# A change to a kernel

A Trainium2 kernel in Tile. Each change is traced through the code before it is run; then its result is given, and at the end why.

## The inputs

From the reference program:

~~~python
D_MODEL = 1024
BATCH = 1
SEQ = 2048
DEPTH = 1
DEC_BATCH = 8
DEC_SEQ = 16
PAST_LEN = 128
CHUNK = 64
GDN_HEADS = 4
GDN_HEAD_DIM = 128
GDN_WIDTH = GDN_HEADS * GDN_HEAD_DIM
SC_WIDTH = D_MODEL - GDN_WIDTH
GDN_CONV = 4
SC_CONV = 3
D_FF = -(-8 * D_MODEL // (3 * 256)) * 256
EPS = 1e-6
OFF_QKV = 3 * GDN_WIDTH
OFF_Z = OFF_QKV + GDN_WIDTH
OFF_B = OFF_Z + GDN_HEADS
OFF_A = OFF_B + GDN_HEADS
OFF_SB = OFF_A + SC_WIDTH
OFF_SC = OFF_SB + SC_WIDTH
IN_DIM = OFF_SC + SC_WIDTH
kernel_name = 'hybrid_gdn_shortconv_stream_step'
_drawn_inputs = setup_inputs
def setup_inputs(seed: int = 0) -> dict:
    key = jax.random.key(seed)
    ks = jax.random.split(key, 24)
    f32 = jnp.float32
    def nrm(k, shape, scale):
        return jax.random.normal(k, shape, f32) * scale
    def gain(k, shape):
        return 1.0 + 0.02 * jax.random.normal(k, shape, f32)
    dt = jnp.exp(jax.random.uniform(ks[9], (DEPTH, GDN_HEADS), f32, np.log(1e-3), np.log(1e-1)))
    return {
        'x_prompt': nrm(ks[0], (BATCH, SEQ, D_MODEL), 1.0),
        'x_sample': nrm(ks[1], (DEC_BATCH, DEC_SEQ, D_MODEL), 1.0),
        'cache_gdn_conv': nrm(ks[2], (DEPTH, DEC_BATCH, GDN_CONV - 1, 3 * GDN_WIDTH), 1.0),
        'state_gdn': nrm(ks[3], (DEPTH, DEC_BATCH, GDN_HEADS, GDN_HEAD_DIM, GDN_HEAD_DIM), 0.05),
        'cache_sc_conv': nrm(ks[4], (DEPTH, DEC_BATCH, SC_CONV - 1, SC_WIDTH), 1.0),
        'norm_mix_pre': gain(ks[5], (DEPTH, D_MODEL)),
        'w_in': nrm(ks[6], (DEPTH, D_MODEL, IN_DIM), D_MODEL ** -0.5),
        'conv_qkv_w': nrm(ks[7], (DEPTH, GDN_CONV, 3 * GDN_WIDTH), GDN_CONV ** -0.5),
        'a_log': jnp.log(jax.random.uniform(ks[8], (DEPTH, GDN_HEADS), f32, 1.0, 16.0)),
        'dt_bias': dt + jnp.log(-jnp.expm1(-dt)),
        'gdn_norm_w': gain(ks[10], (DEPTH, GDN_HEAD_DIM)),
        'conv_sc_w': nrm(ks[11], (DEPTH, SC_CONV, SC_WIDTH), SC_CONV ** -0.5),
        'w_o': nrm(ks[12], (DEPTH, D_MODEL, D_MODEL), D_MODEL ** -0.5),
        'norm_mix_post': gain(ks[13], (DEPTH, D_MODEL)),
        'norm_ffn_pre': gain(ks[14], (DEPTH, D_MODEL)),
        'w_gate': nrm(ks[15], (DEPTH, D_MODEL, D_FF), D_MODEL ** -0.5),
        'w_up': nrm(ks[16], (DEPTH, D_MODEL, D_FF), D_MODEL ** -0.5),
        'w_down': nrm(ks[17], (DEPTH, D_FF, D_MODEL), D_FF ** -0.5),
        'norm_ffn_post': gain(ks[18], (DEPTH, D_MODEL)),
    }
def setup_inputs(seed=0):
    import zlib
    import numpy as np
    out = dict(_drawn_inputs(seed))
    spreads = {}
    factors = {'gdn_norm_w': 5.744, 'norm_mix_post': 3.327, 'norm_ffn_pre': 3.429, 'norm_ffn_post': 5.037}
    for name, (base, spread) in spreads.items():
        noise = np.random.default_rng([zlib.crc32(name.encode()), seed]).standard_normal(out[name].shape)
        drawn = base * np.exp(spread * noise) if base else spread * noise
        out[name] = __import__('jax').numpy.asarray(drawn.astype(out[name].dtype))
    for name, factor in factors.items():
        out[name] = (out[name] * factor).astype(out[name].dtype)
    return out
~~~

## The kernel

This version passes the check below. Parts that the changes do not touch are left out, as marked.

~~~python
from contextlib import ExitStack
import numpy as np
import concourse.bass as bass
import concourse.tile as tile
from concourse import mybir
from concourse._compat import with_exitstack
F32 = mybir.dt.float32
F32R = mybir.dt.float32r
BF16 = mybir.dt.bfloat16
AF = mybir.ActivationFunctionType
ALU = mybir.AluOpType
PSUM = bass.MemoryType.PSUM
DRAM = bass.MemoryType.DRAM
P = 128
D = 1024
KD = D // P
H = 4
DFF = 2816
NF = DFF // P
NT = 17
SAMPLE = 16
NS = 8
LS = 16
EPS = 1e-6
NEG = -1.0e30
GROUPS = [[0, 1, 2], [3, 4, 5, 6], [7, 8, 9, 10], [11, 12, 16], [13, 14, 15]]
PLACE = {t: (gi, i) for gi, g in enumerate(GROUPS) for i, t in enumerate(g)}
MAXT = max(len(g) for g in GROUPS)
W1 = MAXT * P
WF = max(W1, 2 * P + NS * (LS + 3))
RAWG = -1
AX = mybir.AxisListType
# ... lines 33 to 40 stand in the diff
NPD, NPT, NPG = 3, 2, 2
NR, NKV, NACC = 3, 2, 3
XKB = 4
NHX = 2
NWB = 12
NDA = 6
NDR = 4
NWE = 4
NSP = 2
NDQ = 12
NDW = 21
FGROUPS = [list(range(0, 6)), list(range(6, 12)), list(range(12, 17))]
FPLACE = {t: (gi, i) for gi, g in enumerate(FGROUPS) for i, t in enumerate(g)}
FCHUNKS = [range(0, 4), range(4, 8), range(8, 12), range(12, 16), range(16, 22)]
FCH = {f: (ch, kk) for ch, c in enumerate(FCHUNKS) for kk, f in enumerate(c)}
CONSTS = {"ident": (0, 128), "ones": (128, 256), "tri_p": (256, 384), "tri_s": (384, 512),
          "blk_s": (512, 640), "smask": (640, 648), "neg_p": (648, 776), "neg_s": (776, 904)}
NCONST = 1416
def shape_constants():
    c = np.zeros((P, NCONST), np.float32)
    i = np.arange(P)
    c[:, 0:128] = np.eye(P)
    c[:, 128:256] = 1.0
    c[:, 256:384] = i[:, None] <= i[None, :]
    same = (i[:, None] // LS) == (i[None, :] // LS)
    c[:, 384:512] = same & (i[:, None] <= i[None, :])
    c[:, 512:640] = same
    c[:, 648:776] = np.where(c[:, 256:384] > 0, 0.0, NEG)
    c[:, 776:904] = np.where(c[:, 384:512] > 0, 0.0, NEG)
    c[:, 640:648] = (i[:, None] // LS) == np.arange(NS)[None, :]
    e = np.arange(512)[None, :]
    c[:, 904:1416] = e // 16 == 2 * (e % 16) + i[:, None] // 16 % 2
    return c
@with_exitstack
def kernel_body(
    ctx: ExitStack,
    tc: tile.TileContext,
    x,
    xT,
    xs0,
    w_in,
    w_ba,
    w_o,
    w_gu,
    w_dn,
    conv_w,
    sc_w,
    cache_c,
    cache_s,
    state,
    vecs,
    rows_,
    gates,
    gsc,
    consts,
    y,
    conv_p,
    sc_p,
    state_p,
    conv_s,
    sc_s,
    state_s,
):
    nc = tc.nc
    V, A, G, T = nc.vector, nc.scalar, nc.gpsimd, nc.tensor
# ... lines 106 to 115 left out
    x2d = [dram.tile([P, D], F32, name=f"x2d{t}") for t in range(NT)]
# ... lines 117 to 130 left out
    def rstd(small, ss, n, scale, eps, tag):
        m = small.tile([P, n], F32, tag=tag[0] + "m", name=tag + "m")
        V.tensor_scalar(out=m, in0=ss, scalar1=scale, scalar2=eps, op0=ALU.mult, op1=ALU.add)
        r = small.tile([P, n], F32, tag=tag + "r", name=tag + "r")
        G.tensor_tensor(out=r, in0=m, in1=neghalf[:, :n], op=ALU.pow)
        return r
# ... lines 137 to 140 left out
    ps_o, ps_a = ExitStack(), ExitStack()
    ps_p = ctx.enter_context(ExitStack())
    with ExitStack() as ph:
# ... lines 144 to 147 left out
        small = ph.enter_context(tc.tile_pool(name="small", bufs=2))
# ... lines 149 to 162 left out
        inner = ph.enter_context(ExitStack())
# ... lines 164 to 167 left out
        cp = inner.enter_context(tc.tile_pool(name="cp", bufs=2))
# ... lines 169 to 184 left out
        def split(xk, k, c, hi, lo):
# ... lines 186 to 188 left out
            V.scalar_tensor_tensor(l[:, :c], xk[:, :c], g_pre[:, k:k + 1],
                                   h[:, :c].bitcast(F32), op0=ALU.mult, op1=ALU.subtract)
            hi.append(h)
            lo.append(l)
        def x_rows_load(tiles, i, nx):
            if not i:
                nx["ss"] = small.tile([P, 2 * MAXT], F32, tag="xss", name="xss")
            nx["xt"] = []
            for q in range(2):
                xt = cp.tile([P, W1], F32, tag="x", name="xt")
                with tc.issue_after(wloads[-1].ins):
                    nc.sync.dma_start(out=xt, in_=x[tiles[i], :, q * 512:(q + 1) * 512])
                nx["xt"].append(xt)
        def x_rows(i, nx):
            for q, xt in enumerate(nx["xt"]):
                acc = nx["ss"][:, q * MAXT + i:q * MAXT + i + 1]
                with tc.issue_after(mark["A"].ins):
                    A.activation(xt, xt, AF.Square, accum_out=acc)
        def x_spread(tiles, nx):
            n = len(tiles)
            ss = nx["ss"]
            V.tensor_add(ss[:, :n], ss[:, :n], ss[:, MAXT:MAXT + n])
            nx["rb"] = spread(rstd(small, ss[:, :n], n, 1.0 / D, EPS, "x"), n)
            nx["hi"], nx["lo"], nx["xk"] = [], [], []
        def x_load(tiles, k, nx):
            c, (gi, _) = len(tiles) * P, PLACE[tiles[0]]
            xk = xbuf() if k < KD - 2 else cp.tile([P, W1], F32, tag="x", name="xt")
            o = sum(len(g) for g in GROUPS[:gi]) * P
            with tc.issue_after(wloads[-1].ins):
                nc.sync.dma_start(out=xk[:, :c], in_=xT[k, :, o:o + c])
            nx["xk"].append(xk)
        def x_norm(tiles, k, nx):
            c, xk = len(tiles) * P, nx["xk"][k]
            with tc.issue_after(mark["V"].ins):
# ... lines 223 to 227 left out
        def weights(j, gi):
# ... lines 229 to 231 left out
            if not (gi <= late or (gi == RAWG and j % 2)):
                wloads.append(nc.sync.dma_start(out=w2.bitcast(F32), in_=wsplit[j]))
                while stores:
                    stores.pop()()
# ... lines 236 to 243 left out
            wloads.append(wload)
            while stores:
                stores.pop()()
            if gi == late:
                stores.append(lambda: nc.sync.dma_start(out=wsplit[j], in_=w2.bitcast(F32)))
# ... lines 249 to 251 left out
        def fetch():
            if order:
                j, gi = order.pop(0)
                pending.append((j, *weights(j, gi)))
# ... lines 256 to 260 left out
        def taps(acc, raw, w, n):
            for d in range(n - 1):
                r = V.scalar_tensor_tensor(acc, raw(d), w[:, d:d + 1], acc, op0=ALU.mult, op1=ALU.add)
# ... lines 264 to 271 left out
        def conv_qkv(tiles, ci, ps, dst, rb):
# ... lines 273 to 276 left out
            acc = cp.tile([P, WF], F32, tag="acc", name="acc", bufs=NACC)
# ... lines 278 to 288 left out
            if rb is None and npr == n:
                A.activation(acc[:, :f], ps[:, :f], AF.Copy, scale=w[:, 3:4])
            else:
                A.activation(acc[:, :f], R[:, 3:3 + f], AF.Copy, scale=w[:, 3:4])
            mark["V"] = taps(acc[:, :f], lambda d: R[:, d:d + f], w, 4)
            mark["A"] = A.activation(dst[:, :pc], acc[:, :pc], AF.Silu)
            if npr < n:
                A.activation(sl(dst[:, pc:c]), segments(acc, pc, 0, 3 + LS)[:, :, 3:], AF.Silu)
# ... lines 297 to 301 left out
        def sumsq(ps, n, ss, h):
            sq = cp.tile([P, W1], F32, tag="cs", name="sq")
            A.activation(sq[:, :n * P], ps[:, :n * P], AF.Square)
            V.tensor_reduce(out=ss[:, :4 * n].rearrange("p (t h) -> p h t", h=H)[:, h], in_=sq[:, :n * P].rearrange("p (t d) -> p t d", d=P),
                            axis=AX.X, op=ALU.add)
        def sm(nm, w=4 * MAXT):
            return small.tile([P, w], F32, tag=nm, name=nm)
        def finish_block(j, ps, g):
            tiles, n, rb = g["tiles"], g["n"], g["rb"]
            c = n * P
            pc = g["npr"] * P
            kind, h = BLOCKS[j]
            if kind == "k":
                o = gp.tile([P, W1], F32, tag="kT", name="kT", bufs=H)
                conv_qkv(tiles, 4 + h, ps, o, rb)
                g["kT"].append(o)
# ... lines 318 to 322 left out
            if kind == "q":
                o = gp.tile([P, W1], F32, tag="qT", name="qT", bufs=H)
                conv_qkv(tiles, h, ps, o, rb)
                g["qT"].append(o)
# ... lines 327 to 352 left out
            if kind == "H":
                cs = g["cs"]
                g["acc"] = acc = cp.tile([P, WF], F32, tag="acc", name="acc", bufs=NACC)
# ... lines 356 to 366 left out
                mark["A"] = A.activation(acc[:, :f], u[:, 2:2 + f], AF.Copy, scale=w[:, 2:3])
                mark["V"] = taps(acc[:, :f], lambda d: u[:, d:d + f], w, 3)
            if kind == "B":
                acc = g["acc"]
                last = h == 3 and g["gi"] + 1 == len(GROUPS)
                yo = wk.tile([P, W1], F32, tag="ye", name="yo") if last else cp.tile([P, W1], F32, tag="cs", name="yo")
                V.tensor_mul(yo[:, :pc], acc[:, :pc], ps[:, :pc])
                if pc < c:
                    V.tensor_mul(v(yo), segments(acc, pc, 0, 2 + LS)[:, :, 2:], v(ps))
                if rb is not None:
                    V.tensor_mul(yo[:, :c], yo[:, :c], rb[:, :c])
                if last:
                    last_stores.append((mixs[g["gi"]][:, h, :], yo[:, :c]))
# ... lines 380 to 395 left out
        def gate_rates(g):
# ... lines 397 to 408 left out
            V.scalar_tensor_tensor(ab[:, :m], yv[:, :m], -1.0, yv[:, :m], op0=ALU.mult, op1=ALU.max)
# ... lines 410 to 412 left out
            V.scalar_tensor_tensor(cr[:, :m], u[:, :m], -1.0, e[:, :m], op0=ALU.add, op1=ALU.subtract)
# ... lines 414 to 422 left out
        def gate_sums(g):
# ... lines 424 to 440 left out
            with tc.issue_after(A.activation(tl[:, :m], tl[:, :m], AF.Exp).ins):
# ... lines 442 to 458 left out
            grow = dram.tile([4 * MAXT, P], F32, name=f"grow{g['gi']}")
# ... lines 460 to 462 left out
        def decay_mask(g):
            dt, nG = g["dt"], g["nG"]
            with tc.issue_after(mark["V"].ins):
                for i, t in enumerate(g["tiles"]):
                    for h in range(H):
                        V.scalar_tensor_tensor(dt[:, i, h, :], dt[:, i, h, :], nG[:, 4 * i + h:4 * i + h + 1],
                                               neg_s if t == SAMPLE else neg_p, op0=ALU.add, op1=ALU.add)
# ... lines 470 to 473 left out
        def key_norms(g):
            m = 4 * g["n"]
            ssk, c2, rt = g["ssk"], sm("c2"), sm("rt")
            V.tensor_scalar_add(ssk[:, :m], ssk[:, :m], EPS)
# ... lines 478 to 525 left out
        def level_a(g):
# ... lines 527 to 531 left out
            for i in range(npr):
                for h in range(H):
                    q = (4 * i + h) * 32
                    for b in (0, 64):
                        r1, r2 = slice(b, b + 32), slice(b + 32, b + 64)
                        T.matmul(ps[r2, q:q + 32], AU[r1, i, h, r2], td[r1, i, h, :], start=True, stop=True)
# ... lines 538 to 544 left out
        def level_b(g):
            npr, ud, xs = g["npr"], g["ud"], g["xs"]
            ps = bank()
            for i in range(npr):
                for h in range(H):
                    q = (4 * i + h) * 32
                    for b in (0, 64):
                        r1, r2 = slice(b, b + 32), slice(b + 32, b + 64)
                        T.matmul(ps[r2, q:q + 32], ud[r2, i, h, :], xs[r2, i, h, 0:32], start=True, stop=True)
                        T.matmul(ps[r1, q:q + 32], xs[r2, i, h, 0:32], ud[r2, i, h, :], start=True, stop=True)
            p4 = lambda r: ps[r, 0:128 * npr].rearrange("p (t h c) -> p t h c", t=npr, h=H)
            for b in (0, 64):
                r1, r2 = slice(b, b + 32), slice(b + 32, b + 64)
                V.tensor_scalar_mul(U[r1, :npr, :, r2], p4(r1), -1.0)
                if b == 0:
                    V.tensor_scalar_mul(AU[r2, :npr, :, r1], p4(r2), -1.0)
# ... lines 561 to 583 left out
        def out_norm(g, i, o):
            sso = small.tile([P, H], F32, tag="sso", name="sso")
            for h in range(H):
                A.activation(junko, o[:, h, :], AF.Square, accum_out=sso[:, h:h + 1])
            e = small.tile([P, H], F32, tag="sqe", name="sqe")
            V.tensor_scalar(out=e, in0=g["ssq"][:, 4 * i:4 * i + 4], scalar1=EPS, scalar2=P * P * EPS, op0=ALU.add, op1=ALU.mult)
            V.tensor_add(e, e, sso)
            f = rstd(small, e, H, 1.0 / P, 0.0, "of")
            for h in range(H):
                A.activation(o[:, h], o[:, h], AF.Copy, scale=f[:, h:h + 1])
        def out_turn(g, i, o):
# ... lines 595 to 598 left out
            V.scalar_tensor_tensor(ot, h4(ps), g_hd, g["sz"][:, :, i * P:(i + 1) * P], op0=ALU.mult, op1=ALU.mult)
            if i + 1 < g["npr"] or g["gi"] + 1 < len(GROUPS):
                nc.scalar.dma_start(out=mixo[g["tiles"][i]], in_=ot)
            else:
                last_stores.append((mixo[g["tiles"][i]], ot))
# ... lines 604 to 608 left out
        def chunk(g, i):
# ... lines 610 to 615 left out
            for h in range(H):
                q = 4 * i + h
                V.scalar_tensor_tensor(r[:, h], ps[:, h * P:(h + 1) * P], g["neG"][:, q:q + 1], g["vt"][:, h, i],
                                       op0=ALU.mult, op1=ALU.add)
# ... lines 620 to 637 left out
            for h in range(H):
                V.scalar_tensor_tensor(Sn[:, h, :], S[:, h, :], g["eL"][:, 4 * i + h:4 * i + h + 1],
                                       ps[:, h * P:(h + 1) * P], op0=ALU.mult, op1=ALU.add)
# ... lines 641 to 650 left out
        def sample_start(g, i):
# ... lines 652 to 656 left out
            G.tensor_tensor(out=kl, in0=g["kt"][:, :, i, :], in1=bc(g["tl"][:, 4 * i:4 * i + 4]), op=ALU.mult)
# ... lines 658 to 660 left out
        def sample_head(g, i, h):
# ... lines 662 to 674 left out
            V.scalar_tensor_tensor(r[:, h, :], ps[:, :P], smp["neG"][:, h:h + 1], g["vt"][:, h, i, :],
                                   op0=ALU.mult, op1=ALU.add)
# ... lines 677 to 704 left out
        def plan(g, nx, events):
            gi, n, npr = g["gi"], g["n"], g["npr"]
            def at(t, f, *a):
                events.setdefault(t, []).append(lambda: f(*a))
# ... lines 709 to 713 left out
            rates, sums, decay, mask, norms, pairs, load, store, levels, chunks = PLAN[n if gi else 0]
# ... lines 715 to 755 left out
            else:
                at(64, ahead, g)
        def ahead(g):
# ... lines 759 to 771 left out
        region = ph.enter_context(ExitStack())
        region.enter_context(tc.manual_schedule(engines={mybir.EngineType.PE}))
        tiles = GROUPS[0]
# ... lines 775 to 779 left out
        for k in range(KD):
            raw = (U if k < 4 else AU)[:, k % 4].rearrange("p h c -> p (h c)")[:, :c]
            nc.sync.dma_start(out=raw, in_=xs0[k])
            raws.append(raw)
# ... lines 784 to 787 left out
        for k, raw in enumerate(raws):
# ... lines 789 to 793 left out
            else:
                A.activation(sq[:, :c], raw, AF.Square)
                sqs.append(sq)
# ... lines 797 to 800 left out
            matmuls(firsts[q], pending[q][1:], hi, lo, c, range(KD))
        psn = tbank()
        for k, sq in enumerate(sqs):
            for i in range(n):
                T.matmul(psn[:, 2 * i:2 * i + 1], sq[:, i * P:(i + 1) * P], ones[:, 0:1], start=(k == 0 and i == 0),
                         stop=(k == 3 and i == n - 1), skip_group_check=True)
        rx = rstd(small, psn[:, :2 * n].rearrange("p (t c) -> p t c", c=2)[:, :, 0], n, 1.0 / D, EPS, "x")
        started = mark["hi"].ins
        inputs = ExitStack()
        inputs.enter_context(tc.issue_after(started))
        late()
        cw = gp.tile([P, 12, 4], F32, name="cw")
        scw = gp.tile([P, 4, 3], F32, name="scw")
        nc.scalar.dma_start(out=cw, in_=conv_w)
        nc.scalar.dma_start(out=scw, in_=sc_w)
        cch = gp.tile([P, 12, NS, 3], F32, name="cch")
        sch = gp.tile([P, 4, NS, 2], F32, name="sch")
        nc.scalar.dma_start(out=cch, in_=cache_c)
        nc.scalar.dma_start(out=sch, in_=cache_s)
        hist = gp.tile([P, 12, 3], F32, name="hist")
        shist = gp.tile([P, 4, 2], F32, name="shist")
        G.memset(hist, 0.0)
        G.memset(shist, 0.0)
        al = gp.tile([P, 4], F32, name="al")
        nega = gp.tile([P, 4], F32, name="nega")
        nc.scalar.dma_start(out=al, in_=gates[0].partition_broadcast(P))
        A.activation(nega, al, AF.Exp)
        V.tensor_scalar_mul(nega, nega, -1.0)
        gsct = gp.tile([16, 1], F32, name="gsct")
        nc.scalar.dma_start(out=gsct, in_=gsc)
        gbia = gp.tile([16, 1], F32, name="gbia")
        V.memset(gbia, 0.0)
        nc.scalar.dma_start(out=gbia[4:8, :], in_=gates[1].unsqueeze(1))
        wba_r = gp.tile([P, KD, 8], F32, name="wba_r")
        nc.scalar.dma_start(out=wba_r, in_=w_ba)
        inputs.close()
        wba = gp.tile([P, KD, 16], F32R, name="wba")
        A.copy(wba[:, :, 0:8], wba_r)
        V.tensor_sub(wba[:, :, 8:16], wba_r, wba[:, :, 0:8].bitcast(F32))
        gps = gate_matmuls(hi, lo, n)
        rb = spread(rx, n)
        rb2 = small.tile([P, W1], F32, tag="rb2", name="rb2", bufs=1)
        V.tensor_mul(rb2[:, :c], rb[:, :c], rb[:, :c])
        G.memset(U, 0.0)
        events = {}
        for gi, tiles in enumerate(GROUPS):
            g = new_group(gi, hi, lo, rb)
            if gi == 0:
                g["rb2"] = rb2
            nx = {} if gi + 1 < len(GROUPS) else None
            plan(g, nx, events)
            c = len(tiles) * P
            for slot, j in enumerate(SEQS[gi > 0]):
                jj, *w = pending.pop(0)
                assert jj == j
                early = gi == 0 and slot < NPD
                ps = firsts[slot] if early else psd.tile([P, 512], F32, tag="d", name="dbank")
                for s, ks in enumerate((range(0, 3), range(3, 6), range(6, 8))):
                    if not early:
                        matmuls(ps, w, hi, lo, c, ks)
# ... lines 861 to 867 stand in the diff
                            gate_products(g, gps)
                    for f in events.pop(3 * slot + s, ()):
                        f()
            if nx is not None:
                next_rows(gi + 1, nx)
                hi, lo, rb = nx["hi"], nx["lo"], None
            events = {t - 3 * len(BLOCKS): f for t, f in events.items()}
            if SAMPLE in tiles:
                nc.scalar.dma_start(out=conv_s, in_=cch)
                nc.scalar.dma_start(out=sc_s, in_=sch)
        for t in sorted(events):
            for f in events[t]:
                f()
        region.close()
        nc.scalar.dma_start(out=state_p, in_=now["S"])
        nc.scalar.dma_start(out=conv_p, in_=hist)
        nc.scalar.dma_start(out=sc_p, in_=shist)
        inner.close()
        op = ps_o.enter_context(tc.tile_pool(name="op", bufs=1, reuse_waits="tile", side="right"))
        oa = ps_a.enter_context(tc.tile_pool(name="oa", bufs=1, reuse_waits="tile", side="right"))
        pft = ps_p.enter_context(tc.tile_pool(name="pft", bufs=3, space=PSUM, reuse_waits="tile"))
        gpost = op.tile([P, D], F32, name="gpost")
        ojunk = op.tile([P, 512], BF16, name="ojunk")
        spare = [op.tile([P, D], F32, tag="hx", name="hx"), op.tile([P, KD, P], F32, tag="ht", name="ht"),
                 oa.tile([P, KD, P], F32, tag="mr", name="mr")]
        wo = {k: [oa.tile([P, D], F32R, name=f"{nm}{k}") for nm in ("woh", "wol")] for k in reversed(range(KD))}
        woh, wol = ([wo[k][q] for k in range(KD)] for q in range(2))
        ready_m = []
        def mix_split(v):
            mh = oa.tile([P, KD // 2, P], F32R, tag="mh", name="mh", bufs=3)
            ml = oa.tile([P, KD // 2, P], F32R, tag="ml", name="ml", bufs=3)
            A.copy(mh, v)
            V.tensor_sub(ml, v, mh.bitcast(F32))
            return mh, ml
        for k in range(KD):
            wh, wl = wo[k]
            if k < len(early_w):
                for q, v in enumerate(early_w[k]):
                    a, b = (h4(w[:, 512 * q:512 * q + 512]) for w in (wh, wl))
                    A.copy(a, v)
                    V.tensor_sub(b, v, a.bitcast(F32))
            else:
                wr = op.tile([P, D], F32, tag="xo", name="wor", bufs=2)
                nc.sync.dma_start(out=wr, in_=w_o[k])
                A.copy(wh, wr)
                V.tensor_sub(wl, wr, wh.bitcast(F32))
            if k < 2:
                ready_m.append(mix_split(early_m[k]))
# ... lines 916 to 922 stand in the diff
                nc.sync.dma_start(out=mr[0], in_=mixo[t])
                gi, i = PLACE[t]
# ... lines 925 to 930 stand in the diff
                for j in range(4):
                    k = 4 * kh + j
                    for ci, (m_, w_) in enumerate(((mh, woh), (mh, wol), (ml, woh))):
                        for n in range(2):
                            T.matmul(pss[n], m_[:, j, :], w_[k][:, n * 512:(n + 1) * 512],
                                     start=(k == 0 and ci == 0), stop=(k == KD - 1 and ci == 2))
            ss = op.tile([P, 4], F32, tag="oss", name="oss", bufs=2)
            for n in range(2):
                A.activation(ojunk, pss[n], AF.Square, accum_out=ss[:, n:n + 1])
            V.tensor_add(ss[:, 0:1], ss[:, 0:1], ss[:, 1:2])
            r = rstd(op, ss[:, 0:1], 1, 1.0 / D, EPS, "ox")
            for n in range(2):
                c = slice(n * 512, (n + 1) * 512)
                V.scalar_tensor_tensor(pss[n], pss[n], r, gpost[:, c], op0=ALU.mult, op1=ALU.mult)
                V.tensor_add(xt[:, c], xt[:, c], pss[n])
            nc.scalar.dma_start(out=x2d[t], in_=xt)
            for n in range(2):
                A.activation(ojunk, xt[:, n * 512:(n + 1) * 512], AF.Square, accum_out=ss[:, 2 + n:3 + n])
            V.tensor_add(ss[:, 2:3], ss[:, 2:3], ss[:, 3:4])
            r = rstd(op, ss[:, 2:3], 1, 1.0 / D, EPS, "oy")
            hx = op.tile([P, D], F32, tag="hx", name="hx") if t else spare[0]
            V.tensor_scalar_mul(hx, xt, r)
            ht = op.tile([P, KD, P], F32, tag="ht", name="ht") if t else spare[1]
            for n in range(2):
                ps = pft.tile([P, 512], F32, tag="t", name="ftbank")
                for q in range(4):
                    k = 4 * n + q
                    T.transpose(ps[:, q * P:(q + 1) * P], hx[:, k * P:(k + 1) * P], ident)
                V.tensor_mul(ht[:, 4 * n:4 * n + 4, :], ps.rearrange("p (k c) -> p k c", k=4),
                             g_ffn[:, 4 * n:4 * n + 4].unsqueeze(2).broadcast_to([P, 4, P]))
            gi, i = FPLACE[t]
            nc.scalar.dma_start(out=hTd[gi][:, :, i * P:(i + 1) * P], in_=ht)
        for t in range(O_SPLIT):
            o_tile(t)
    nbank = [0]
    def fbank():
        i = nbank[0] % 8
        nbank[0] += 1
        pool, tag = (psd, "d") if i < NPD else (pst, "t") if i < NPD + NPT else (pft, "t")
        return pool.tile([P, 512], F32, tag=tag, name="fbank")
    dring, dprep, cast, wl = {}, [], [], []
    def down_chunk(ch):
        c = len(FCHUNKS[ch]) // 2
        def load(q):
            r = []
            for f in (FCHUNKS[ch][2 * q], FCHUNKS[ch][2 * q + 1]):
                t = dr.tile([P, D], F32, tag="dr", name="dr", bufs=4)
                with tc.issue_after(wl[0].ins) if not dring else ExitStack():
                    nc.sync.dma_start(out=t, in_=w_dn[f])
                r += [t[:, :512], t[:, 512:]]
            return r
        def part(i, q):
            b11, b12, b21, b22 = raw[q]
            if i == 1:
                V.tensor_sub(b11, b12, b11)
            elif i == 2:
                V.tensor_sub(b12, b22, b12)
            elif i == 3:
                V.tensor_sub(b11, b22, b11)
            elif i == 5:
                V.tensor_sub(b11, b11, b21)
            v = (b11, b11, b12, b11, b21, b11, b22)[i]
            n = len(dring)
            m = n % NDW
            pool, b = (dr, NDR) if m < NDR else (da, NDQ) if m < NDR + NDQ else (dn, NDW - NDR - NDQ)
            w = pool.tile([P, 2, 512], F32R, tag="dw", name="dw", bufs=b)
            with tc.issue_after(cast[0].ins) if cast else ExitStack():
                A.copy(w[:, 0], v)
            e = V if n % 3 == 2 else G
            e.tensor_tensor(out=w[:, 1], in0=v, in1=w[:, 0].bitcast(F32), op=ALU.subtract)
            dring[ch, i, q] = w
        raw = {}
        for lo in range(0, c, 2):
            qs = range(lo, min(lo + 2, c))
            for q in qs:
                raw[q] = load(q)
                yield
            for i in range(7):
                for q in qs:
                    part(i, q)
                    yield
    def prep_step(n):
        for _ in range(n):
            if dprep:
                try:
                    next(dprep[0])
                except StopIteration:
                    dprep.pop(0)
    dorder = range(len(FCHUNKS))
    late = ctx.enter_context(ExitStack())
    KH = KD // 2
    PARTS = ("B11", "T3", "T1", "T2", "B21", "T4", "B22")
    HW = max(len(g) for g in FGROUPS) * P // 2
    with ExitStack() as ph:
        fp = ph.enter_context(tc.tile_pool(name="fp", bufs=1, reuse_waits="tile"))
        def ffn_load(gi, fs):
            hw = len(FGROUPS[gi]) * P // 2
# ... lines 1028 to 1034 left out
        def ffn_sums(gi, hs, fs):
            hw = len(FGROUPS[gi]) * P // 2
            t3, t2 = [], []
            for k in range(KH):
                b11, b12, b21, b22 = blocks(gi, hs, k)
                t3.append(fs.tile([P, HW], F32, tag="t3", name="ft3", bufs=KH)[:, :hw])
                V.tensor_sub(t3[k], b22, b12)
                V.tensor_sub(b12, b12, b11)
                if gi:
                    t2.append(fs.tile([P, HW], F32, tag="t2", name="ft2", bufs=KH)[:, :hw])
                    V.tensor_sub(t2[k], b22, b12)
                else:
                    t2.append(b12)
            return t3, t2
        def ffn_prep(gi, hs, sums):
# ... lines 1050 to 1052 left out
            for nm in PARTS:
                for k in range(KH):
# ... lines 1055 to 1065 left out
                    X[nm][0].append(h)
                    X[nm][1].append(l)
                yield X
        with tc.tile_pool(name="fs", bufs=1, reuse_waits="tile") as fs:
            hs = list(ffn_load(0, fs))
            prep = ffn_prep(0, hs, ffn_sums(0, hs, fs))
            for t in range(O_SPLIT, O_SPLIT + len(PARTS)):
                hid = next(prep)
                o_tile(t)
# ... lines 1075 to 1080 left out
        def gu_weights(gi, f):
            pool = fb if (gi * NF + f) % 2 else fe
            rg = pool.tile([P, D], F32, tag="rg", name="rg")
            ru = pool.tile([P, D], F32, tag="ru", name="ru")
# ... lines 1085 to 1113 left out
        def ffetch(n=7):
            if n == 7 and not forder:
                return
            if not fpend or len(fpend[-1][2]) == 7:
                gi, f = forder.pop(0)
                fpend.append((gi, f, [], gu_weights(gi, f)))
            for _ in range(n):
                fpend[-1][2].append(next(fpend[-1][3]))
# ... lines 1122 to 1138 left out
        for t in range(O_SPLIT + len(PARTS), NT):
            if t == NT - 1:
                ffetch(NWE)
            o_tile(t)
# ... lines 1143 to 1145 left out
        side = ExitStack()
        fd = side.enter_context(tc.tile_pool(name="fd", bufs=1, reuse_waits="tile", side="right"))
        ffetch(7 - NWE)
        def gate_up(gi, f, X, banks):
            n = len(FGROUPS[gi])
            hw = n * P // 2
            g_, f_, W, _ = fpend.pop(0)
# ... lines 1153 to 1166 left out
            (V if gi else G).tensor_tensor(out=s7, in0=s7, in1=s5, op=ALU.add)
# ... lines 1168 to 1171 left out
            (V if gi else G).tensor_tensor(out=s7, in0=s7, in1=u2, op=ALU.add)
# ... lines 1173 to 1201 left out
        held, first_parts = {}, []
        for gi in range(len(FGROUPS)):
# ... lines 1204 to 1207 left out
            for f in range(NF):
                gate_up(gi, f, hid, gu_start(gi, f, hid))
                if gi + 1 < len(FGROUPS):
                    if 4 <= f < 4 + KD:
                        with tc.issue_after(wl[0].ins):
                            hs.append(next(hload))
                    if f == NF - 6:
                        t3 = ffn_sums(gi + 1, hs, fd)
                elif f == 10:
                    side.close()
                    dr = late.enter_context(tc.tile_pool(name="dr", bufs=1, reuse_waits="tile", side="right"))
                    c = len(FCHUNKS[0]) // 2
                    a = dr.tile([P, 2, c * P], F32, name="ar0")
                    with tc.issue_after(wl[0].ins):
                        nc.sync.dma_start(out=a, in_=partd[0][0][0, :, 0:2].rearrange("p i q c -> p i (q c)"))
                    first_parts = [dr.tile([P, 2, c * P], F32R, name=f"as0{i}") for i in range(2)]
                    for i, b in enumerate(first_parts):
                        A.copy(b[:, 0], a[:, i])
                        V.tensor_sub(b[:, 1], a[:, i], b[:, 0].bitcast(F32))
                    dprep += [down_chunk(ch) for ch in dorder]
                    prep_step(2)
                elif 10 < f <= 10 + NDR:
                    prep_step(1)
    with ExitStack() as ph:
        da = ph.enter_context(tc.tile_pool(name="da", bufs=1, reuse_waits="tile"))
        dn = ph.enter_context(tc.tile_pool(name="dn", bufs=1, reuse_waits="tile"))
        MC = max(len(c) for c in FCHUNKS)
        def acc_add(dst, ps, eng=V):
            if eng is V:
                V.tensor_add(dst, dst, ps)
            else:
                G.tensor_tensor(out=dst, in0=dst, in1=ps, op=ALU.add)
        def rows(u):
            gi, j = u
            g, hw = FGROUPS[gi][0] * P, len(FGROUPS[gi]) * P // 2
            n = P if j < len(FGROUPS[gi]) // 2 else 64
            return [(g + j * P, n), (g + hw + j * P, n)]
        yr = y.rearrange("t p d -> (t p) d")
        def load_x2(xt, p0, r0, n):
            while n:
                t, o = divmod(r0, P)
                m = min(n, P - o)
                nc.sync.dma_start(out=xt[p0:p0 + m], in_=x2d[t][o:o + m])
                p0, r0, n = p0 + m, r0 + m, n - m
        def split(v, e, first=False):
            n = v.shape[-1]
            a = da.tile([P, 2, MC * P // 2], F32R, tag="as", name="as", bufs=NDA)
            ins = A.copy(a[:, 0, :n], v)
            if first:
                cast[:] = [ins]
            e.tensor_tensor(out=a[:, 1, :n], in0=v, in1=a[:, 0, :n].bitcast(F32), op=ALU.subtract)
            return a
        def load_parts(src, lo, hi):
            n = src.shape[-2] * P
            a = da.tile([P, 4, MC * P // 2], F32, tag="ar", name="ar", bufs=3)
            nc.sync.dma_start(out=a[:, :hi - lo, :n], in_=src[:, lo:hi].rearrange("p i q c -> p i (q c)"))
            return [a[:, i, :n] for i in range(hi - lo)]
        def product(ps, ch, a, i, start):
            c = len(FCHUNKS[ch]) // 2
            while (ch, i, c - 1) not in dring:
                prep_step(1)
            for q in range(c):
                w = dring[ch, i, q]
# ... lines 1271 to 1295 stand in the diff
            else:
                acc_add(dst, ps)
        def down_pair(ch, u, last):
            gi, j = u
            c = len(FCHUNKS[ch]) // 2
            end = ch == len(FCHUNKS) - 1
            src = partd[gi][ch][j]
            ready = first_parts if (ch, u) == (0, pairs[0]) else []
            parts = (ready or load_parts(src, 0, 2)) + load_parts(src, 2, 4) + load_parts(src, 4, 7)
            if u not in acc:
                acc[u] = dn.tile([P, 4, 512], F32, name=f"acc{gi}_{j}")
            a1, a3, a2, a4 = (acc[u][:, i] for i in range(4))
            b1, b2, b3, b4 = (fbank() for _ in range(4))
            for i, (b, mid, dst) in enumerate(((b1, True, a4), (b2, True, a4), (b3, True, a4), (b4, True, a4),
                                               (b1, False, a1), (b2, False, a2), (b3, False, a3))):
                product(b, ch, ready[i] if i < len(ready) else split(parts[i], V if i in ((0,) if end else (0, 3)) else G, bool(ready)), i, mid)
                if dst is a4 and i:
                    acc_add(a4, b)
                else:
                    evac(dst, b, ch)
                if last:
                    prep_step(c)
            cast.clear()
            if end:
                V.tensor_sub(a2, a4, a2)
# ... lines 1321 to 1327 stand in the diff
            if u not in acc:
                acc[u] = dn.tile([P, 2, 512], F32, name="accs")
            c1, c2 = acc[u][:, 0], acc[u][:, 1]
            b1, b2 = fbank(), fbank()
            a1, a2 = split(a1, V), split(a2, V)
            product(b1, ch, a1, 0, True)
            product(b2, ch, a1, 1, True)
            evac(c2, b1, ch)
            product(b1, ch, a2, 4, False)
            product(b2, ch, a2, 6, False)
            end = ch == len(FCHUNKS) - 1
            with tc.high_priority() if end else ExitStack():
                evac(c1, b1, ch)
                acc_add(c2, b2)
            if end:
                r1, r2 = rows(u)
# ... lines 1344 to 1350 stand in the diff
                gpo = dn.tile([P, D], F32, name="gpo")
                nc.sync.dma_start(out=gpo, in_=rows_[1].partition_broadcast(P))
                junk = dn.tile([P, 512], BF16, name="junkd")
            spare = 0 if end else NDW - 7 * (len(chunk) // 2) + 2
            for k, u in enumerate(pairs):
                down_pair(ch, u, k == len(pairs) - 1)
                if k == 0 and not end:
                    down_single(ch, single)
                elif 2 <= k <= 6:
                    prep_step(spare * (k - 1) // 5 - spare * (k - 2) // 5)
            if end:
                down_single(ch, single)
def pack(i):
    f = {k: np.asarray(v) for k, v in i.items()}
    a = {}
    a["x"] = np.concatenate([f["x_prompt"].reshape(16, P, D), f["x_sample"].reshape(1, P, D)])
    xt = a["x"].reshape(NT * P, D).T.reshape(KD, P, NT * P)
    a["xT"] = np.concatenate([xt[:, :, t * P:(t + 1) * P] for g in GROUPS for t in g], axis=2)
    a["xs0"] = a["xT"][:, :, :len(GROUPS[0]) * P]
    w = f["w_in"][0]
    off = {"q": 0, "k": 512, "v": 1024, "z": 1536, "B": 2056, "C": 2568, "H": 3080}
    order = [("k", h) for h in range(4)] + [("v", h) for h in range(4)] + [("q", h) for h in range(4)]
    order += [("z", h) for h in range(4)]
    for b in range(4):
        order += [("C", b), ("H", b), ("B", b)]
    a["w_in"] = np.stack([w[:, off[c] + P * b:off[c] + P * (b + 1)].reshape(KD, P, P).transpose(1, 0, 2) for c, b in order])
    a["w_ba"] = w[:, 2048:2056].reshape(KD, P, 8).transpose(1, 0, 2)
    a["w_o"] = f["w_o"][0].reshape(KD, P, D)
    gu = np.stack([f["w_gate"][0], f["w_up"][0]])
    a["w_gu"] = gu.reshape(2, KD, P, NF, P).transpose(3, 0, 2, 1, 4)
    a["w_dn"] = f["w_down"][0].reshape(NF, P, D)
    a["conv_w"] = f["conv_qkv_w"][0].reshape(4, 12, P).transpose(2, 1, 0)
    a["sc_w"] = f["conv_sc_w"][0].reshape(3, 4, P).transpose(2, 1, 0)
    a["cache_c"] = f["cache_gdn_conv"][0].reshape(NS, 3, 12, P).transpose(3, 2, 0, 1)
    a["cache_s"] = f["cache_sc_conv"][0].reshape(NS, 2, 4, P).transpose(3, 2, 0, 1)
    a["state"] = f["state_gdn"][0]
    a["vecs"] = np.concatenate([f["norm_mix_pre"][0].reshape(KD, P).T, f["norm_ffn_pre"][0].reshape(KD, P).T,
                                f["gdn_norm_w"][0].reshape(1, P).T], axis=1)
    a["rows"] = np.concatenate([f["norm_mix_post"], f["norm_ffn_post"]])
    a["gates"] = np.concatenate([f["a_log"], f["dt_bias"]])
    a["gsc"] = np.array(([-1.0] * 4 + [1.0] * 4) * 2, np.float32).reshape(16, 1)
    a["consts"] = shape_constants()
    return {k: np.ascontiguousarray(v) for k, v in a.items()}
_OUTS = [("y", (NT, P, D)), ("conv_p", (P, 12, 3)), ("sc_p", (P, 4, 2)), ("state_p", (P, H, P)),
         ("conv_s", (P, 12, NS, 3)), ("sc_s", (P, 4, NS, 2)), ("state_s", (NS, H, P, P))]
def kernel(**inputs):
    import concourse.bacc as bacc
    from concourse.bass_utils import run_bass_kernel_spmd
    nc = bacc.Bacc("TRN2", target_bir_lowering=False, num_devices=1, dynamic_dma_scratch_size=1024)
    arrays, args = {}, []
    for name, a in pack(inputs).items():
        arrays[f"in_{name}"] = a
        args.append(nc.dram_tensor(f"in_{name}", a.shape, mybir.dt.from_np(a.dtype), kind="ExternalInput").ap())
    for name, shape in _OUTS:
        args.append(nc.dram_tensor(f"out_{name}", shape, F32, kind="ExternalOutput").ap())
    with tile.TileContext(nc, schedule_with_timeline_sim=TLS) as tc:
        kernel_body(tc, *args)
    r = run_bass_kernel_spmd(nc, [arrays], core_ids=[0])
    o = {name: np.asarray(r.results[0][f"out_{name}"]) for name, _ in _OUTS}
    return (
        o["y"][:16].reshape(1, 2048, D),
        o["y"][16].reshape(8, 16, D),
# ... lines 1413 to 1419 left out
~~~

## The check

Each version is built for the chip and then run in the instruction-level simulator with its race detector on. The run must end, and the outputs must be finite and agree with the reference within bounds. A version can fail by a data race, a semaphore race, a deadlock, NaN or inf, wrong values, a read of memory that it has not written, or a refusal by the build. The simulator fills memory that was never written with NaN and refuses most reads of bytes that still belong to an earlier tile. Tile gives a tile its slot at its first write; tiles of one tag take their slots in the order in which the code first writes them, while other ready work may be reordered; a deadlock over slots is found when the kernel is built. The race detector takes semaphore waits and drains, with what follows from them, as order. Queue order serves between TensorE's matmuls and transposes, except in the row-tile case below; on another engine it does not order a compute instruction's write after an earlier compute instruction's read, whatever the distance. It also counts as data races, when nothing orders them, two engines on one PSUM bank and 32-partition quadrant, reads included; two matmuls from different row tiles of one tiling mode into one bank and quadrant; and two Pool instructions in which different Q7 cores both read or both write the same 16 partitions, the cores being counted from each operand's start partition. A wait on an engine's compute instruction covers its earlier compute instructions. Most reads of SBUF or PSUM bytes last written under another tensor's name are refused, padding included.

## Change 1, to the kernel above

~~~diff
--- before.py
+++ after.py
@@ -33,8 +33,8 @@
 BLOCKS = [(kind, h) for kind in "kvqz" for h in range(H)] + [(kind, b) for b in range(4) for kind in "CHB"]
 SEQS = ([0, 12, 1, 13, 2, 14, 3, 15, 8, 16, 9, 17, 10, 18, 11, 19, 4, 20, 5, 21, 6, 7, *range(22, 28)],
         [*range(0, 4), *range(8, 12), *range(12, 16), *range(4, 8), *range(16, 28)])
-PLAN = {0: (13, 18, 20, 26, 30, 32, 36, 50, (53, 56, 58, 60), 70),
-        3: (6, 12, 15, 22, 17, 27, 31, 47, (51, 54, 56, 58), 61),
+PLAN = {0: (13, 18, 20, 26, 34, 35, 39, 53, (64, 67, 69, 71), 73),
+        3: (6, 12, 15, 22, 17, 27, 31, 47, (51, 54, 57, 59), 61),
         4: (6, 12, 15, 20, 17, 24, 29, 42, (45, 48, 50, 52), 55)}
 TLS = True
 O_SPLIT = 8
@@ -861,7 +861,7 @@
                     if s == 2:
                         later = finish_block(j, ps, g)
                         if later:
-                            wait = 6 if gi else 7 if BLOCKS[j][0] == "v" else 10
+                            wait = 10 - n if gi else 7 if BLOCKS[j][0] == "v" else 13
                             events.setdefault(3 * slot + wait, []).insert(0, later)
                         fetch()
                         if gi == 0 and slot == 0:
@@ -916,7 +916,8 @@
         for a, b in last_stores:
             nc.sync.dma_start(out=a, in_=b)
         nc.sync.dma_start(out=gpost, in_=rows_[0].partition_broadcast(P))
-        def o_tile(t):
+        def o_load(t):
+            mr = None
             if t:
                 m = oa.tile([P, KD, P], F32, tag="mr", name="mr") if t > 1 else spare[2]
                 mr = m[:, 0:4], m[:, 4:8]
@@ -925,6 +926,10 @@
                 nc.sync.dma_start(out=mr[1], in_=mixs[gi][:, :, i * P:(i + 1) * P])
             xt = op.tile([P, D], F32, tag="xo", name="xo", bufs=2)
             nc.sync.dma_start(out=xt, in_=x[t])
+            return mr, xt
+        ahead = []
+        def o_tile(t):
+            mr, xt = ahead.pop() if ahead else o_load(t)
             pss = [psd.tile([P, 512], F32, tag="d", name="dbank"), tbank()]
             for kh in range(2):
                 mh, ml = mix_split(mr[kh]) if t else ready_m[kh]
@@ -1271,25 +1276,31 @@
                 for ci, (x_, y_) in enumerate(((0, 0), (0, 1), (1, 0))):
                     T.matmul(ps, a[:, x_, q * P:(q + 1) * P], w[:, y_], start=(start and q == 0 and ci == 0),
                              stop=(q == c - 1 and ci == 2), skip_group_check=True)
-        def finish(v, places, tail=False):
+        def finish(v, places, tail=False, hold=False):
             xt = dr.tile([P, D], F32, tag="dr", name="xr", bufs=4)
             for p0, (r0, n) in places:
                 load_x2(xt, p0, r0, n)
             ss = dn.tile([P, 2], F32, tag="ss2", name="fss2", bufs=2)
             for h in range(2):
-                if h and tail:
-                    V.scalar_tensor_tensor(junk, v[:, h], 1.0, v[:, h], op0=ALU.mult, op1=ALU.mult, accum_out=ss[:, h:h + 1])
-                else:
-                    A.activation(junk, v[:, h], AF.Square, accum_out=ss[:, h:h + 1])
+                A.activation(junk, v[:, h], AF.Square, accum_out=ss[:, h:h + 1])
             V.tensor_add(ss[:, 0:1], ss[:, 0:1], ss[:, 1:2])
             r = rstd(dn, ss[:, 0:1], 1, 1.0 / D, EPS, "f2")
             for h in range(2):
-                V.tensor_mul(v[:, h], v[:, h], gpo[:, 512 * h:512 * h + 512])
-            for h in range(2):
+                ins = V.tensor_mul(v[:, h], v[:, h], gpo[:, 512 * h:512 * h + 512])
+            def rest(h, ins=None):
                 c = slice(512 * h, 512 * h + 512)
-                V.scalar_tensor_tensor(xt[:, c], v[:, h], r, xt[:, c], op0=ALU.mult, op1=ALU.add)
+                with tc.issue_after(ins.ins) if ins else ExitStack():
+                    ins = V.scalar_tensor_tensor(xt[:, c], v[:, h], r, xt[:, c], op0=ALU.mult, op1=ALU.add)
                 for p0, (r0, n) in places:
                     (nc.sync if h else nc.scalar).dma_start(out=yr[r0:r0 + n, c], in_=xt[p0:p0 + n, c])
+                return ins
+            if hold:
+                held_rows.append(rest)
+                return
+            for h in range(2):
+                if tail:
+                    held_rows[0](h, ins)
+                ins = rest(h)
         def evac(dst, ps, ch):
             if ch == 0:
                 A.copy(dst, ps)
@@ -1321,7 +1332,7 @@
                 V.tensor_sub(a3, a4, a3)
                 r1, r2 = rows(u)
                 finish(acc[u][:, 0:2], [(0, r1)])
-                finish(acc[u][:, 2:4], [(0, r2)])
+                finish(acc[u][:, 2:4], [(0, r2)], hold=last)
         def down_single(ch, u):
             src = lastd[ch]
             a1, a2 = load_parts(src, 0, 2)
@@ -1344,7 +1355,7 @@
                 finish(acc[u], [(0, r1), (64, r2)], True)
         pairs = [(gi, j) for gi, g in enumerate(FGROUPS) for j in range(len(g) // 2)]
         single = (len(FGROUPS) - 1, len(FGROUPS[-1]) // 2)
-        acc = {}
+        acc, held_rows = {}, []
         for ch, chunk in enumerate(FCHUNKS):
             end = ch == len(FCHUNKS) - 1
             if ch == 1:
~~~

### Trace

**Step 1. The hunks in order.**
- `PLAN` rows 0 and 3 move event times. Row 0 goes to norms 34, pairs 35, load 39, store 53, levels 64 to 71 and chunks 73. Row 3 moves its last two levels to 57 and 59. No shapes change.
- `wait` becomes `10 - n` for later groups, and 13 for the non-"v" case of group 0.
- `o_tile` is divided into `o_load` (tags "mr" and "xo", DMAs on sync) and `o_tile`, with a new list `ahead`.
- `finish` gains `hold`. The Vector square with `accum_out` goes, the scaling moves into a closure `rest(h, ins)`, and `held_rows` keeps one such closure. It touches "dr" in `dr`, and "ss2", "fm" and "f2r" in `dn`.
- `down_pair` passes `hold=last`.
- `held_rows` is created beside `acc`.

**Step 2. PLAN and wait.**
For gi > 0 the wait is `10 - n`: n=4 gives 6, as before, and n=3 gives 7. For group 0, "k", "q" and the like go from 10 to 13, and the "v" case stays at 7. The events are keyed `3 * slot + wait`. Leftovers past 84 are carried by `t - 3 * len(BLOCKS)`, and 28 blocks give 84.

Could a late finisher fall behind a consumer? In group 0, SEQS puts "k" blocks 0 to 3 at slots 0, 2, 4 and 6. If block 3 has a `later`, it falls at 18 + 13 = 31, before norms at 34 and pairs at 35. The "q" blocks 8 to 11 sit at slots 8, 10, 12 and 14; the last gives 42 + 13 = 55, before levels at 64. The last "v" block, 7, is at slot 21: 63 + 7 = 70, before chunks at 73.

In row 3 the order is k, q, z, v. The "v" blocks are at slots 12 to 15; the last gives 45 + 7 = 52, before chunks at 61. The "k" block at slot 3 gives 9 + 7 = 16, before norms at 17. The "q" block at slot 7 gives 21 + 7 = 28, after pairs at 27, which matters only if pairs needed q. Which kinds return a `later`, and what `pairs` reads, are in lines left out, so that stays open at low weight.

**Step 3. `o_load` and the name `ahead`.**
`def ahead(g)` already exists in the body of `kernel_body`, and `ahead = []` rebinds the same local. Could `at(64, ahead, g)` then pick up the list? `plan` runs in the group loop and binds the function as `f` in the lambda at that time. The leftover events run in `for t in sorted(events)` before `region.close()`. The list is assigned only afterwards, so both uses see the right object.

No printed line fills the list, so `ahead.pop() if ahead else o_load(t)` always calls `o_load(t)`. For t=0, `mr` is None and `ready_m[kh]` is used. For t≥1, "mr" then "xo" are taken in the former order. The hunk is neutral.

**Step 4. Who calls `finish` with `hold` and `tail`.**
In the last chunk (ch=4, `end` true), pairs are gi 0: 3, gi 1: 3, gi 2: 2 (lengths 6, 6, 5 halved), eight in all. For k=0 to 6 both calls have hold false: `rest(0)`, then `rest(1)`, with `ins` unused inside except as the default None. So these are ordinary: r is read, and the slot is freed before the next r.

For k=7, `last` is true. The first call is ordinary; the second builds xt, ss, r and the two products, appends `rest` and returns. Call its scale tile r_h. Its readers are not yet emitted. Then `down_single(ch, single)` runs and ends in `finish(acc[u], [(0, r1), (64, r2)], True)`, with scale r_t.

**Step 5. Tiles that now live across calls.**
"dr" has bufs=4: the first call of k=7, the held xt and the tail xt need three slots. The weights were all loaded through `prep_step` before the last products, so this one has room.

"ss2" has bufs=2, and ss is not read by `rest`. "fm" is read by the Pool power only, and closes inside `rstd`.

That leaves r. `rstd` writes `r = small.tile([P, n], F32, tag=tag + "r", name=tag + "r")`, with no `bufs`. The pool passed is `dn`, made with `tile_pool(name="dn", bufs=1, reuse_waits="tile")`. So "f2r" has exactly one slot.

**Step 6. The single slot, traced.**
Does r_t get its slot? r_t's first write is the Pool `G.tensor_tensor(out=r, ..., op=ALU.pow)` in the tail's `rstd`. The slot belongs to r_h until all of r_h's accessors are done. Those accessors are its own power and the two `V.scalar_tensor_tensor(xt[:, c], v[:, h], r, ...)` of the held closure, h=0 and h=1, both emitted after the tail's `rstd`.

Reordering could in principle let both held operations go before r_t is written, since nothing in them reads r_t. The loop decides whether that is allowed:

- h=0: `held_rows[0](0, ins)`, where `ins` is the tail's last `V.tensor_mul(v[:, h], ..., gpo...)`. That product needs no r_t, so the held operation for h=0 can run.
- then `ins = rest(0)`: the tail's operation for h=0, which reads r_t.
- h=1: `held_rows[0](1, ins)`. The wrapper `with tc.issue_after(ins.ins)` orders the held operation for h=1 behind the tail's operation for h=0, both on Vector.

So held(1) comes after tail(0); tail(0) reads r_t; r_t's write waits for the slot of r_h; and that slot is freed only after held(1). That is a closed cycle, and no reordering of other ready work opens it, because the edge from tail(0) to held(1) is explicit.

**Step 7. The remaining places in `finish`.**
The square now runs on `A.activation` for both halves. It is a legal Scalar form with `accum_out`, and `junk` is written by one engine only. The products feed `v` in SBUF (`acc` tiles), legal for Vector. Python late binding is sound: `rest` closes over xt, v, r and places of its own call, so the held closure uses r_h and not r_t. The `ins` parameter shadows the outer name, as intended. The values would be right if the schedule existed.

**Step 8. Weighing.**
The cycle over the one "f2r" slot is certain on every schedule, and a slot deadlock is found at build time, ahead of any simulated access. The open point in Step 2 concerns only ordering inside unseen lines and would come later or not at all. The forecast is that the build stops on a deadlock, with the tail's scale tile waiting for the slot of the held one.

Verdict before the run: it deadlocks (chance of passing: 4 in 100).

### Result

The version deadlocked.

~~~text
DeadlockException: Deadlock detected!
Tile f2r_24900 (needed by I-24901, InstTensorTensor from kernel.py::135) is waiting for a slot of tag 'f2r' (without tag= or offset=, a tile's tag is its name) of pool 'dn' (bufs=1); all of that tag's slots are held by f2r_24838.
If the tiles on a line above must be live at the same time, raise bufs= for their tag or give some of them another tag.
  line 1417, in kernel: with tile.TileContext(nc, schedule_with_timeline_sim=TLS) as tc:
~~~

## Trying a fix

Step 6 found it: f2r_24838 is the scale tile of the held closure, f2r_24900 the tail's, and I-24901 its Pool power at line 135. With bufs=1 the two need separate slots. A second tag for the tail keeps held operations between the tail's, as intended.

~~~diff
--- before.py
+++ after.py
@@ -1285,5 +1285,5 @@
                 A.activation(junk, v[:, h], AF.Square, accum_out=ss[:, h:h + 1])
             V.tensor_add(ss[:, 0:1], ss[:, 0:1], ss[:, 1:2])
-            r = rstd(dn, ss[:, 0:1], 1, 1.0 / D, EPS, "f2")
+            r = rstd(dn, ss[:, 0:1], 1, 1.0 / D, EPS, "f3" if tail else "f2")
             for h in range(2):
                 ins = V.tensor_mul(v[:, h], v[:, h], gpo[:, 512 * h:512 * h + 512])
~~~

The tail's power writes tag f3r, so it no longer waits for held(1). Both tags still share fm, whose held reader is a Pool power already free to run. The four dr slots cover the held and tail rows, and ss2 has two. The cost is one more single-column tile in dn; a full SBUF would refuse it. The moved PLAN events remain a small risk, since the build stopped before the simulator. Chance of passing: 87 in 100.

The patched version passed the check.

The run confirms that the build now orders the program, that the added tile fits in `dn`, and that the moved events and held rows pass; it proves no hunk alone, and the patched version was not run on a chip. The patch cures the fault and adds no order. It gives up no overlap and no part of the change, only space for one more column tile. No printed line shows another place to mend.

## Why change 1 failed

The rule that decides the case: tiles of one tag share its `bufs` slots, and a slot passes on only when all of the old tile's accessors are done, here down to its last reader. Before the change each `finish` traced both readers of its scale before it returned, so the next scale waited only for work that did not depend on it. Here the `issue_after` edge puts the held scale's last reader behind a reader of the tail's scale, so no order of other ready work frees the slot.

On a chip. The build stops while the instructions are being ordered, so no program exists and nothing reaches a chip.

On a chip. The build stops while the instructions are being ordered, so no program exists and nothing reaches a chip.

The trace in hindsight. Step 6 decided it, with the single slot established in Step 5 and the callers in Step 4.

One sentence of Step 2 is false: "n=4 gives 6, as before". The printed loop over `GROUPS` sets `c` but not `n`, so at `wait = 10 - n` the name likely still holds the tile count of `GROUPS[0]`, 3 (its assignment is in a left-out line), and the wait is then 7 in every later group. The deadlock does not turn on it. The recounted slots hold: 18 + 13 = 31, 42 + 13 = 55, 63 + 7 = 70, 45 + 7 = 52, 28 against pairs at 27.

Step 2 rested on left-out lines for which kinds return a `later` and what `pairs` reads. The patched version keeps the same `PLAN` and wait, and its run met no fault there. Step 5's claim that the weights were all loaded before the tail was not worked through; the patched version keeps the three "dr" tiles too, and it passed.

To carry over. When a change postpones the readers of a tile past the next call that takes the same tag, count that tag's slots for the tiles now alive together, and check whether an explicit edge or a data dependence puts any of the old tile's readers behind an access of the new one.
